# A change to a kernel

A Trainium2 kernel in raw Bass. Each change is traced through the code before it is run; then its result is given, and at the end why.

## The inputs

From the reference program:

~~~python
D_MODEL = 1024
BATCH = 1
SEQ = 256
DEPTH = 2
N_A_LAYERS = DEPTH // 2
N_B_LAYERS = DEPTH - N_A_LAYERS
HG_HEADS = 8
HG_DK = D_MODEL // HG_HEADS
HG_DV = D_MODEL // HG_HEADS
HG_KEY = HG_HEADS * HG_DK
HG_VAL = HG_HEADS * HG_DV
HG_CHUNK = 64
ATT_HEADS = 8
ATT_HD = D_MODEL // ATT_HEADS
ATT_SCALE = ATT_HD ** -0.5
MOBA_BLOCK = 256
MOBA_TOPK = 3
Q_CHUNK = 16
NUM_BUCKETS = 32
MAX_DISTANCE = 1024
N_GROUPS = 4
EXPERTS_PER_GROUP = 8
N_EXPERTS = N_GROUPS * EXPERTS_PER_GROUP
EXPERT_TOPK = 2
EXPERT_FF = D_MODEL // 2
ROW_BLOCK = 128
EPS = 1e-6
kernel_name = 'hgrn2_moba_yoco_hmoe'
_drawn_inputs = setup_inputs
def setup_inputs(seed: int = 0) -> dict:
    key = jax.random.key(seed)
    ks = jax.random.split(key, 24)
    def nrm(k, shape, scale):
        return jax.random.normal(k, shape, jnp.float32) * scale
    res = (2.0 * DEPTH) ** -0.5
    return {
        'x': nrm(ks[0], (BATCH, SEQ, D_MODEL), 1.0),
        'mix_norm': 1.0 + nrm(ks[1], (DEPTH, D_MODEL), 0.05),
        'ffn_norm': 1.0 + nrm(ks[2], (DEPTH, D_MODEL), 0.05),
        'hg_w_in': nrm(ks[3], (N_A_LAYERS, D_MODEL, 2 * HG_KEY + 2 * HG_VAL), D_MODEL ** -0.5),
        'hg_lb': nrm(ks[4], (N_A_LAYERS + 1, HG_KEY), 0.5),
        'hg_o_norm': 1.0 + nrm(ks[5], (N_A_LAYERS, HG_DV), 0.05),
        'hg_w_out': nrm(ks[6], (N_A_LAYERS, HG_VAL, D_MODEL), HG_VAL ** -0.5 * res),
        'kv_norm': 1.0 + nrm(ks[7], (D_MODEL,), 0.05),
        'w_kv': nrm(ks[8], (D_MODEL, 2 * ATT_HEADS * ATT_HD), D_MODEL ** -0.5),
        'k_norm': 1.0 + nrm(ks[9], (ATT_HD,), 0.05),
        'att_w_q': nrm(ks[10], (N_B_LAYERS, D_MODEL, ATT_HEADS * ATT_HD), D_MODEL ** -0.5),
        'q_norm': 1.0 + nrm(ks[11], (N_B_LAYERS, ATT_HD), 0.05),
        'att_w_o': nrm(ks[12], (N_B_LAYERS, ATT_HEADS * ATT_HD, D_MODEL), (ATT_HEADS * ATT_HD) ** -0.5 * res),
        'rel_bias': nrm(ks[13], (NUM_BUCKETS, ATT_HEADS), 0.5),
        'moe_w_group': nrm(ks[14], (DEPTH, D_MODEL, N_GROUPS), D_MODEL ** -0.5),
        'moe_b_group': nrm(ks[15], (DEPTH, N_GROUPS), 0.01),
        'moe_w_expert': nrm(ks[16], (DEPTH, D_MODEL, N_EXPERTS), D_MODEL ** -0.5),
        'moe_b_expert': nrm(ks[17], (DEPTH, N_EXPERTS), 0.01),
        'moe_w_in': nrm(ks[18], (DEPTH, N_EXPERTS, D_MODEL, 2 * EXPERT_FF), D_MODEL ** -0.5),
        'moe_w_out': nrm(ks[19], (DEPTH, N_EXPERTS, EXPERT_FF, D_MODEL), EXPERT_FF ** -0.5 * res),
    }
def setup_inputs(seed=0):
    import zlib
    import numpy as np
    out = dict(_drawn_inputs(seed))
    spreads = {}
    factors = {'kv_norm': 4.582,
     'k_norm': 8.0,
     'q_norm': 5.829,
     'moe_b_group': 6.703,
     'moe_b_expert': 5.332}
    for name, (base, spread) in spreads.items():
        noise = np.random.default_rng([zlib.crc32(name.encode()), seed]).standard_normal(out[name].shape)
        drawn = base * np.exp(spread * noise) if base else spread * noise
        out[name] = __import__('jax').numpy.asarray(drawn.astype(out[name].dtype))
    for name, factor in factors.items():
        out[name] = (out[name] * factor).astype(out[name].dtype)
    return out
~~~

## The kernel

This version passes the check below. Parts that the changes do not touch are left out, as marked.

~~~python
import concourse.bass as bass
from concourse import mybir
from contextlib import ExitStack
FP32 = mybir.dt.float32
I32 = mybir.dt.int32
U8 = mybir.dt.uint8
ALU = mybir.AluOpType
ACT = mybir.ActivationFunctionType
AX = mybir.AxisListType
P = 128
T = 256
TT = T // P
D = 1024
KD = D // P
H = 8
LEVELS = 7
NG, EG = 4, 8
E = NG * EG
FF = 512
KF = FF // P
EPS = 1e-6
QSCALE = float(P) ** -0.5
BLK = 64
CAP = 64
PAIRS = E // 2
RING = 8
UN = 4
ITERS = PAIRS // UN
TURNS = 6 * UN // RING
MIX0, MOE0 = 0, 10
MIX1 = MOE0 + 6 * PAIRS - 1
MOE1 = MIX1 + 8
MOE = [MOE0, MOE1]
NR = 3 * P
XR = 16
FIRST = P + 7 * KD + 2 * H
LATE = 404 + 2 * KD * (NG + E)
(POW_MIX0, _, POW_O, _, _, _, POW_FFN0, _, POW_MIX1, _, POW_K, POW_Q, POW_FFN1, _) = range(1, 15)
def build(nc, x, hg_w_in, hg_w_out, w_kv, att_w_q, att_w_o, rel_bias, moe_w_in, moe_w_out, c_first, c_late, c_masks, c_bucket, c_future, out):
    with ExitStack() as ctx:
        def sb(name, shape, dt=FP32):
            return ctx.enter_context(nc.sbuf_tensor(name, shape, dt))
        def sem(name):
            return ctx.enter_context(nc.semaphore(name))
        ctx.enter_context(nc.allow_non_contiguous_dma(reason="small vectors spread over partitions"))
        ps = ctx.enter_context(nc.psum_tensor("ps", [P, 8, 512], FP32))
        bias_dram = nc.dram_tensor("bias_scratch", (H, P * (NR + 1)), FP32, kind="Internal").ap()
# ... lines 48 to 52 left out
        before = late[:, 0:P]
        ones = sb("ones", [P, P])
        masks = sb("masks", [P, LEVELS + 1, P], U8)
        slot = late[:, P:P + BLK]
        prio = late[:, P + BLK:P + BLK + EG]
# ... lines 58 to 76 left out
        def region(i, k=1):
            return work[:, i:i + k, :].rearrange("p r n -> p (r n)")
        hT = region(0).rearrange("p (k t) -> p k t", t=T)
# ... lines 80 to 82 left out
        sdiag = region(4).rearrange("p (b t) -> p b t", t=P)
        scross = region(5)[:, 0:1024].rearrange("p (h t) -> p h t", t=P)
        t_odd = region(5)[:, 1024:2048]
        v_all = region(6).rearrange("p (a n) -> p a n", n=D)
        gate = region(7).rearrange("p (a n) -> p a n", n=D)
# ... lines 88 to 144 left out
        biasload, biasout = sem("bias_in"), sem("bias_out")
        setup = sem("memsets_done")
        dv = sem("dve_step")
# ... lines 148 to 154 left out
        f_done, f_exp, k_ready, q_done, q_ready = (sem(n) for n in ("f_done", "f_exp", "k_ready", "q_done", "q_ready"))
        lev_done, upd_ready, pred_done = sem("level_done"), sem("level_operands"), sem("level_scores")
        vg_done, v_ready, g_exp, gate_ready = (sem(n) for n in ("vg_done", "v_ready", "g_exp", "gate_ready"))
        cross_ready = sem("cross_ready")
# ... lines 159 to 185 left out
        def chunk(c):
            return ring[:, c % RING, :]
        def in_extra(r, it):
            return is_int(it, 0) and r == RING
        def last_pair(it, u):
            return is_int(it, ITERS - 1) and u == UN - 1
        def ring_chunk(layer, r, it):
            return MOE[layer] + r - (0 if is_int(it, 0) and r < RING else 1)
        def gate_or_up(layer, r, it):
            c = extra if in_extra(r, it) else chunk(ring_chunk(layer, r, it))
            return rows_view(c)
        def up_view(c):
            return chunk(c).rearrange("p (k n) -> p k n", n=512)
        def down_view(c):
            return chunk(c).rearrange("p (k n) -> p k n", n=D)
        def rows_view(c):
            return c.rearrange("p (k n) -> p k n", n=2 * FF)
        def rows_of(w, half):
            return w.rearrange("(p k) n -> p k n", k=KD)[:, half * (KD // 2):(half + 1) * (KD // 2), :]
        def down_rows(w):
            return w.rearrange("(p k) n -> p k n", k=KF)
        def over_pairs(eng, body):
            body(0)
            with eng.Fori(1, ITERS - 1) as it:
                body(it)
            body(ITERS - 1)
        def is_int(v, n):
            return type(v) is int and v == n
        block = ctx.enter_context(nc.Block())
        @block.sync
        def _(sp):
            for a in range(TT):
                sp.dma_start(xs[:, a, :], x[0, a * P:(a + 1) * P, :]).then_inc(x_in[a], 16)
            sp.dma_start(first[:], c_first).then_inc(first_in, 16)
            def expert_read(layer, r, it=0):
                q = layer * PAIRS + r // 6
                if r % 6 < 2:
                    return rows_done, it * UN + (q + 1)
                if r % 6 < 4:
                    return up_done, it * (2 * UN) + (2 * q + 2)
                return down_done, it * (2 * UN) + (2 * q + 2)
            def read(c):
                if c >= MOE1:
                    return expert_read(1, c - MOE1 + 1)
                if c >= MIX1:
                    return ((kq_done, 2), (kq_done, 4), (kq_done, 6), (kq_done, 8), (av_done, 2), (av_done, 4),
                            (pr_done, 7), (pr_done, 8))[c - MIX1]
                if c >= MOE0:
                    return expert_read(0, c - MOE0 + 1)
                return ((f_done, 2), (f_done, 4), (q_done, 2), (q_done, 4), (vg_done, 2), (vg_done, 4), (vg_done, 6),
                        (vg_done, 8), (pr_done, 3), (pr_done, 4))[c]
            def load(c, dst, src):
                if c >= RING:
                    sp.wait_ge(*read(c - RING))
                sp.dma_start(dst, src).then_inc(loaded[c % RING], 16)
            def load_expert(layer, r, dst, src, it):
                c = ring_chunk(layer, r, it)
                if in_extra(r, it):
                    if layer == 0:
                        sp.wait_ge(o_done, 4)
                        sp.wait_ge(og_ready, 2 * TT)
                    else:
                        sp.wait_ge(pv_done, 4)
                        sp.wait_ge(mx_ready, H)
                    sp.dma_start(dst, src).then_inc(extra_in, 16)
                    return
                if is_int(it, 0) and r < RING:
                    sp.wait_ge(*read(c - RING))
                elif is_int(it, 0) and r < 2 * RING + 1:
                    sp.wait_ge(*expert_read(layer, r - RING - 1, it))
                else:
                    sp.wait_ge(*expert_read(layer, r - RING, it))
                sp.dma_start(dst, src).then_inc(loaded[c % RING], 16)
            def cols(w, j):
                return w[:, j * 512:(j + 1) * 512].rearrange("(k p) n -> p k n", p=P)
            f_cols = cols(hg_w_in[0], 2)
            sp.dma_start(up_view(MIX0)[:, :, 0:256], f_cols[:, :, 0:256]).then_inc(part_in, 16)
            sp.dma_start(up_view(MIX0)[:, :, 256:512], f_cols[:, :, 256:512]).then_inc(loaded[MIX0 % RING], 16)
            load(MIX0 + 1, up_view(1), cols(hg_w_in[0], 3))
            sp.dma_start(rbw, rel_bias).then_inc(rb_in, 16)
            sp.dma_start(bucket, c_bucket).then_inc(rb_in, 16)
            sp.dma_start(future, c_future).then_inc(rb_in, 16)
            sp.dma_start(masks[:], c_masks).then_inc(masks_ld, 16)
            sp.dma_start(late[:], c_late).then_inc(late_in, 16)
            for c, j in enumerate((0, 1, 6, 7, 4, 5)):
                load(MIX0 + 2 + c, up_view(MIX0 + 2 + c), cols(hg_w_in[0], j))
            for j in range(2):
                load(MIX0 + 8 + j, up_view(MIX0 + 8 + j), cols(hg_w_out[0], j))
            def expert_chunk(layer, j, e, copy, c):
                if j < 4:
                    copy(rows_view(chunk(c)), rows_of(moe_w_in[layer, e], j // 2))
                else:
                    copy(down_view(c), down_rows(moe_w_out[layer, e]))
            def experts(layer):
                def load_next(r, it):
                    if in_extra(r, it):
                        load_expert(layer, r, gate_or_up(layer, r, it), rows_of(moe_w_in[layer, 2 + r % 2], 1), it)
                    else:
                        expert_chunk(layer, r % 6, it * (2 * UN) + (2 * (r // 6) + r % 2),
                                     lambda dst, src: load_expert(layer, r, dst, src, it), ring_chunk(layer, r, it))
                def body(it):
                    order = list(range(6 * UN))
                    if is_int(it, 0):
                        order = order[0:6] + [8] + order[6:8] + order[9:]
                    if is_int(it, ITERS - 1):
                        order = order[:-4]
                    for r in order:
                        load_next(r, it)
                    if is_int(it, ITERS - 1):
                        load_last(it)
                def load_last(it):
                    for r in (6 * UN - 4, 6 * UN - 2):
# ... lines 298 to 300 left out
                        for part in range(2):
                            for x2 in range(2):
                                e = E - 2 + x2
                                if r == 6 * UN - 4:
                                    ks = slice(part * (KD // 4), (part + 1) * (KD // 4))
                                    dst = rows_view(chunk(c + x2))[:, ks, :]
                                    src = rows_of(moe_w_in[layer, e], 1)[:, ks, :]
                                    part_in = up_part_in
                                else:
# ... lines 310 to 312 left out
                                    part_in = down_part_in
                                sp.dma_start(dst, src).then_inc(loaded[(c + x2) % RING] if part else part_in, 16)
                over_pairs(sp, body)
                over(layer)
# ... lines 317 to 339 left out
            sp.wait_ge(out_done, 16 * TT)
            sp.wait_ge(biasout, 16)
        @block.gpsimd
        def _(pool):
# ... lines 344 to 346 left out
            def root(i, c0, c1):
                pool.wait_ge(ms_ready, i)
                pool.tensor_tensor(rstd[:, c0:c1], ms[:, c0:c1], mhalf[:, c0:c1], ALU.pow).then_inc(rstd_ready, 1)
            def roots(i, n):
                for a in range(TT):
                    root(i + a, a * n, (a + 1) * n)
# ... lines 353 to 355 left out
            pool.dma_start(bias_dram.rearrange("h (p n) -> h p n", p=P)[:, :, 0:NR],
                           brow.unsqueeze(1).to_broadcast([H, P, NR])).then_inc(biasout, 16)
            for g in range(4):
                root(POW_O + g, 4 * g, 4 * g + 4)
            roots(POW_FFN0, 1)
            pool.wait_ge(biasout, 16)
            pool.wait_ge(up_done, 4)
            pool.dma_start(bias, bass.AP(bias_dram.tensor, P - 1, [[NR, P], [P * (NR + 1), H], [1, T]])).then_inc(biasload, 16)
# ... lines 364 to 369 left out
        def _(act):
            def transposed(n, a, bank, dsts):
                act.wait_ge(nt_done, 2 * n + 2)
                ts = slice(a * P, (a + 1) * P)
                for dst, w in dsts:
                    src = ps[:, bank + 1, :].rearrange("p (k t) -> p k t", t=P)
                    for j in range(4):
                        i = act.activation(dst[:, 4 + j, ts], src[:, j, :], ACT.Copy, scale=wcol[:, w, 4 + j:5 + j])
                    i.then_inc(hT_act, 1)
            act.wait_ge(x_in[1], 16)
            act.activation(xn[:, 1, :], xs[:, 1, :], ACT.Square, accum_out=ms[:, 1:2]).then_inc(x_squared, 1)
            act.wait_ge(first_in, 16)
            for a in range(TT):
                transposed(a, a, 4 + 2 * a, [(hT, 0)])
            act.wait_ge(lb_in, 1)
            act.activation(lbw[:, 2:4, :], lbw[:, 0:2, :], ACT.Exp).then_inc(lb_exp, 1)
            for hp in range(4):
                act.wait_ge(f_done, hp + 1)
                act.activation(f_all[:, hp * 512:(hp + 1) * 512], ps[:, hp, :], ACT.Exp, scale=-1.0).then_inc(f_exp, 1)
            for hp in range(4):
                act.wait_ge(q_done, hp + 1)
                act.activation(qp_all[:, hp * 512:(hp + 1) * 512], ps[:, 4 + hp, :], ACT.Copy,
                               scale=QSCALE).then_inc(q_ready, 1)
            for i in range(4):
                act.wait_ge(vg_done, i + 1)
                act.activation(gate[:, i % 2, (i // 2) * 512:(i // 2 + 1) * 512], ps[:, 4 + i, :], ACT.Exp,
                               scale=-1.0).then_inc(g_exp, 1)
            act.wait_ge(biasout, 16)
            for i in range(4):
                act.wait_ge(vg_done, 5 + i)
                act.copy(v_all[:, i % 2, (i // 2) * 512:(i // 2 + 1) * 512], ps[:, 4 + i, :]).then_inc(v_ready, 1)
            for g in range(4):
                if g == 2:
                    act.wait_ge(lev_done, 9)
                    act.wait_ge(upd_ready, 8)
                    act.copy(scross, ps[:, 0:2, :].rearrange("p b (h t) -> p (b h) t", t=P)).then_inc(cross_ready, 1)
                act.wait_ge(o_done, g + 1)
                act.activation(osq[:, g // 2, (g % 2) * 512:(g % 2 + 1) * 512], ps[:, 4 + g, :],
                               ACT.Square).then_inc(osq_done, 1)
            def oT_tile(n, a, dst):
                for b in range(2):
                    act.wait_ge(ot_done, 2 * n + b + 1)
                    act.copy(dst[:, 4 * b:4 * b + 4, a * P:(a + 1) * P],
                             ps[:, 2 * a + b, :].rearrange("p (k t) -> p k t", t=P)).then_inc(oT_ready, 1)
            for a in range(TT):
                oT_tile(a, a, oT)
            def weighted_columns(layer, buf, half, bank):
                for k in range(4):
                    i = act.activation(xgT[:, buf, 4 * half + k, :], ps[:, bank, k * P:(k + 1) * P], ACT.Copy,
                                       scale=wrow[:, layer, 4 * half + k:4 * half + k + 1])
                return i
            def over(layer):
# ... lines 422 to 424 left out
                with act.If(n > 1):
                    with act.Fori(1, n) as b:
                        with act.Fori(0, PAIRS) as q:
# ... lines 428 to 430 left out
                            weighted_columns(layer, 0, 1, 5)
                            act.copy(spread, ps[:, 0, 0:T]).then_inc(s["xg"], 1)
                            act.wait_ge(s["up"], v)
                            act.activation(en, ps[:, 6, :], ACT.Exp, scale=-1.0).then_inc(s["exp"], 1)
                            act.wait_ge(s["y"], v)
                            act.copy(y, ps[:, 6:8, :].rearrange("p b n -> p (b n)")).then_inc(s["ye"], 1)
                    act.wait_ge(s["end"], 1)
            def moe(layer):
                for a in range(TT):
                    transposed((2, 6)[layer] + a, a, 2 * a, [(hrT, 3 + layer)])
                act.wait_ge(gl_ready, layer + 1)
                act.activation(gex, gpr, ACT.Exp).then_inc(gl_exp, 1)
                act.wait_ge(el_ready, layer + 1)
                act.activation(e2, dd, ACT.Exp).then_inc(el_exp, 1)
                P0 = layer * PAIRS
                def first_gathered(half):
                    act.wait_ge(gat_done, 2 * layer + half + 1)
                    if layer:
                        act.wait_ge(up_done, 2 * P0)
                    weighted_columns(layer, 0, half, 7 if half else 4).then_inc(xg_ready, 1)
                def sorted_columns(k):
                    act.wait_ge(cg_done, KD * layer + k + 1)
                    act.activation(xc[:, k, :], ps[:, k % 4, :], ACT.Copy,
                                   scale=wrow[:, layer, k:k + 1]).then_inc(cg_ready, 1)
                def windows(it, u):
                    q = P0 + u
                    if is_int(it, 0) and u == 1:
                        act.wait_ge(cg_ready, KD * (layer + 1))
                        act.wait_ge(win_ready, layer + 1)
                    if not (type(it) is int and it * UN + q < 2):
                        act.wait_ge(up_done, it * (2 * UN) + 2 * (q - 1))
                    for x2 in range(2):
                        e = it * (2 * UN) + (2 * u + x2)
                        at = act.value_load(win[0:1, layer, bass.ds(e, 1)], min_val=0, max_val=2 * T - BLK)
                        act.copy(xgT[:, u % 2, :, x2 * BLK:(x2 + 1) * BLK],
                                 xc[:, :, bass.ds(at, BLK)]).then_inc(xg_ready, 1)
                def body(it):
                    for u in range(UN):
# ... lines 469 to 472 left out
                        if not (type(it) is int and it * UN + q < 1):
                            act.wait_ge(hid_ready, it * UN + q)
                        act.activation(en, ps[:, 6, :], ACT.Exp, scale=-1.0).then_inc(exp_done, 1)
                        if first:
                            for k in range(KD // 2):
# ... lines 478 to 480 left out
                        for half in range(2):
                            act.wait_ge(down_done, it * (2 * UN) + (2 * q + 1 + half))
                            if not (type(it) is int and it * UN + q < 1):
                                act.wait_ge(c_done, it * (2 * UN) + 2 * q)
                            act.copy(y[:, half * 512:(half + 1) * 512], ps[:, 6 + half, :]).then_inc(y_ready, 1)
                        if first:
                            for k in range(KD // 2, KD):
# ... lines 488 to 496 left out
            for i in range(8):
# ... lines 498 to 502 left out
                act.activation(dst[:, a, half * 512:(half + 1) * 512], ps[:, (i // 4) * 4 + 2 * a + half, :],
                               ACT.Square, scale=rstd[:, XR + a:XR + a + 1]).then_inc(sq_done, 1)
            def heads_T(i0, dst, w):
                for b in range(4):
                    act.wait_ge(tkq_done, i0 + b + 1)
                    act.activation(dst[:, 2 * b:2 * b + 2, :], ps[:, i0 + b, :].rearrange("p (k t) -> p k t", t=T),
                                   ACT.Copy, scale=kqcol[:, w:w + 1]).then_inc(kqT_ready, 1)
            def att_v(i):
                act.wait_ge(av_done, i + 1)
                act.activation(v_all[:, i % 2, (i // 2) * 512:(i // 2 + 1) * 512], ps[:, i, :], ACT.Copy,
                               scale=rstd[:, XR + i % 2:XR + i % 2 + 1]).then_inc(av_ready, 1)
            def head_exp(h):
                act.wait_ge(mx_ready, h + 1)
                act.activation(prob[:, h, 0:P], prob[:, h, 0:P], ACT.Exp, bias=nmax[:, h, 0:1],
                               accum_out=esum[:, h, 0:1])
                act.activation(prob[:, h, P:NR], prob[:, h, P:NR], ACT.Exp, bias=nmax[:, h, 1:2],
                               accum_out=esum[:, h, 1:2]).then_inc(ex_done, 1)
            def prob_T(h):
                act.wait_ge(pt_done, h + 1)
                act.copy(probT[:, h, :], ps[:, 4 + h % 4, 0:NR]).then_inc(pT_ready, 1)
            def heads_o(b):
                act.wait_ge(pv_done, b + 1)
                act.copy(oT[:, 2 * b:2 * b + 2, :], ps[:, b, :].rearrange("p (k t) -> p k t", t=T))\
                   .then_inc(oT_ready, 1)
# ... lines 527 to 545 left out
        def _(dve):
            steps = [0]
            def link(ins):
                steps[0] += 1
                ins.then_inc(dv, 1)
                dve.wait_ge(dv, steps[0])
            def mean_ready(c0, c1, width):
                dve.tensor_scalar(ms[:, c0:c1], ms[:, c0:c1], 1.0 / width, EPS, ALU.mult, ALU.add)\
                   .then_inc(ms_ready, 1)
            def rms(i, c0, c1, width, meanwhile=lambda: None):
                mean_ready(c0, c1, width)
                meanwhile()
                dve.wait_ge(rstd_ready, i)
            def transposed(n, a, bank, dsts):
                dve.wait_ge(nt_done, 2 * n + 1)
                ts = slice(a * P, (a + 1) * P)
                for dst, w in dsts:
                    src = ps[:, bank, :].rearrange("p (k t) -> p k t", t=P)
                    dve.tensor_tensor(dst[:, 0:4, ts], src, wcol[:, w, 0:4].unsqueeze(2).to_broadcast([P, 4, P]),
                                      ALU.mult).then_inc(hT_dve, 1)
            def norm(i, junk, dst, src, a, meanwhile=lambda: None):
                link(dve.tensor_tensor_reduce(out=junk[:, a, :], in0=xs[:, a, :], in1=xs[:, a, :], scale=1.0,
                                              scalar=0.0, op0=ALU.mult, op1=ALU.add, accum_out=ms[:, a:a + 1]))
                rms(i + a, a, a + 1, D, meanwhile)
                dve.tensor_scalar(dst, src, rstd[:, a:a + 1], None, ALU.mult).then_inc(xn_ready, 1)
            def norm_rows(i, a, meanwhile=lambda: None):
                norm(i, hn, hn_rows[:, a], xs[:, a, :].rearrange("p (q k) -> p q k", k=KD), a, meanwhile)
            def add_projection(n, a, half):
                dve.wait_ge(pr_done, 4 * n + 2 * a + half + 1)
                dst = xs[:, a, half * 512:(half + 1) * 512]
                dve.tensor_tensor(dst, dst, ps[:, 4 + 2 * a + half, :], ALU.add).then_inc(x_added, 1)
                dve.wait_ge(x_added, 4 * n + 2 * a + half + 1)
            def projected_and_normed(n, i):
                add_projection(n, 0, 0)
                add_projection(n, 0, 1)
                norm_rows(i, 0)
                transposed((2, 6)[n], 0, 0, [(hrT, 3 + n)])
                add_projection(n, 1, 0)
                add_projection(n, 1, 1)
                norm_rows(i, 1, lambda: transposed((2, 6)[n] + 1, 1, 2, [(hrT, 3 + n)]))
# ... lines 586 to 605 left out
            for hp in range(4):
                sl = slice(hp * 512, (hp + 1) * 512)
                dve.wait_ge(f_exp, hp + 1)
                link(dve.tensor_scalar(f_all[:, sl], f_all[:, sl], 1.0, None, ALU.add))
                link(dve.reciprocal(f_all[:, sl], f_all[:, sl]))
                for h in (2 * hp, 2 * hp + 1):
                    hs = slice(h * T, (h + 1) * T)
                    i = dve.tensor_scalar(f_all[:, hs], f_all[:, hs], lbw[:, 1, h:h + 1], lbw[:, 0, h:h + 1],
                                          ALU.mult, ALU.add)
# ... lines 615 to 620 left out
            def level(l):
                dve.wait_ge(lev_done, l + 1)
                m = 1 << l >> 1
                if l == 0:
                    dve.tensor_tensor(qp_all, qp_all, f_all, ALU.mult).then_inc(upd_ready, 1)
                else:
                    t_now, t_next = (f_all, t_odd) if l % 2 else (t_odd, f_all)
                    tv = t_now[:, 0:2048 // m].rearrange("p (b two) -> p b two", two=2)
                    qv = qp_all.rearrange("p (b two m) -> p b two m", two=2, m=m)
                    kv = ks_all.rearrange("p (b two m) -> p b two m", two=2, m=m)
                    nb = 2048 // (2 * m)
                    dve.tensor_tensor(qv[:, :, 1, :], qv[:, :, 1, :],
                                      tv[:, :, 0].unsqueeze(2).to_broadcast([P, nb, m]), ALU.mult)
                    dve.tensor_tensor(kv[:, :, 0, :], kv[:, :, 0, :],
                                      tv[:, :, 1].unsqueeze(2).to_broadcast([P, nb, m]), ALU.mult)\
                       .then_inc(upd_ready, 1)
                    if l < LEVELS:
                        link(dve.tensor_tensor(t_next[:, 0:nb], tv[:, :, 0], tv[:, :, 1], ALU.mult))
                dve.copy_predicated(sdiag, masks[:, l:l + 1, :].to_broadcast([P, 2 * H, P]),
                                    ps[:, 0:4, :].rearrange("p b (h t) -> p (b h) t", t=P)).then_inc(pred_done, 1)
                dve.wait_ge(upd_ready, l + 1)
                dve.wait_ge(pred_done, l + 1)
            def silu_gate(i):
                gv = gate[:, i % 2, (i // 2) * 512:(i // 2 + 1) * 512]
                dve.wait_ge(g_exp, i + 1)
                link(dve.tensor_scalar(gv, gv, 1.0, None, ALU.add))
                link(dve.reciprocal(gv, gv))
                link(dve.tensor_tensor(gv, ps[:, 4 + i, :], gv, ALU.mult))
                g3 = gv.rearrange("p (h n) -> p h n", n=P)
                dve.tensor_tensor(g3, g3, onorm.unsqueeze(1).to_broadcast([P, 4, P]), ALU.mult)\
                   .then_inc(gate_ready, 1)
            dve.wait_ge(masks_ld, 16)
            dve.wait_ge(late_in, 16)
            link(dve.tensor_scalar(kqcol[:, 2:3], kqcol[:, 1:2], QSCALE, None, ALU.mult))
            dve.wait_ge(setup, 3)
            dve.wait_ge(q_ready, 4)
            dve.wait_ge(k_ready, 4)
            for l in range(LEVELS + 1):
                level(l)
                if l < 4:
                    silu_gate(l)
            dve.wait_ge(gate_ready, 4)
            def o_squares(g):
                dve.wait_ge(osq_done, g + 1)
                link(dve.tensor_reduce(ms[:, 4 * g:4 * g + 4], osq[:, g // 2, (g % 2) * 512:(g % 2 + 1) * 512]
                                       .rearrange("p (h n) -> p h n", n=P), AX.X, ALU.add))
                mean_ready(4 * g, 4 * g + 4, P)
            for a in range(TT):
                o_squares(2 * a)
                o_squares(2 * a + 1)
                for g in (2 * a, 2 * a + 1):
                    dve.wait_ge(rstd_ready, POW_O + g)
                    for j in range(4):
                        h = 4 * (g % 2) + j
                        i = dve.scalar_tensor_tensor(og[:, a, h * P:(h + 1) * P], ps[:, 4 + g, j * P:(j + 1) * P],
                                                     rstd[:, 4 * g + j:4 * g + j + 1], gate[:, a, h * P:(h + 1) * P],
                                                     ALU.mult, ALU.mult)
                    i.then_inc(og_ready, 1)
            projected_and_normed(0, POW_FFN0)
            def router(layer):
# ... lines 681 to 685 left out
                def b(v, n):
                    return v.unsqueeze(2).to_broadcast([P, TT, n])
                def one_hot(dst, tmp, v, mx, n):
                    link(dve.tensor_reduce(mx, v, AX.X, ALU.max))
                    link(dve.tensor_tensor(tmp, v, b(mx, n), ALU.is_equal))
                    link(dve.tensor_tensor(tmp, tmp, prio[:, 0:n].unsqueeze(1).to_broadcast([P, TT, n]), ALU.mult))
                    link(dve.tensor_reduce(ss, tmp, AX.X, ALU.max))
                    link(dve.tensor_tensor(dst, tmp, b(ss, n), ALU.is_equal))
                one_hot(goh, gpr, lg[:, :, 0:NG], gmx, NG)
                dve.tensor_tensor(gpr, lg[:, :, 0:NG], b(gmx, NG), ALU.subtract).then_inc(gl_ready, 1)
                link(dve.tensor_tensor(tmp32, lg[:, :, NG:].rearrange("p a (g e) -> p a g e", g=NG),
                                       goh.unsqueeze(3).to_broadcast([P, TT, NG, EG]), ALU.mult))
                link(dve.tensor_reduce(es, tmp32.rearrange("p a g e -> p a e g"), AX.X, ALU.add))
                one_hot(oh1, pr8, es, m1, EG)
# ... lines 700 to 728 left out
            def passes(layer):
                dve.wait_ge(count_done, layer + 1)
                link(dve.tensor_reduce(cmx, ps[:, 6, 0:E], AX.X, ALU.max))
                for j in range(1, 4):
                    i = dve.tensor_scalar(nblf[:, j:j + 1], cmx, float(j * CAP), None, ALU.is_gt)
                link(i)
                link(dve.tensor_reduce(nblf[:, 0:1], nblf[:, 1:4], AX.X, ALU.add))
                dve.tensor_scalar(nblk[:, layer:layer + 1], nblf[:, 0:1], 1.0, None, ALU.add).then_inc(nblk_ready, 1)
# ... lines 737 to 743 left out
                def each(v):
                    return v.unsqueeze(1).to_broadcast([P, TT, E])
# ... lines 746 to 807 left out
            def build_pick(q, signal):
                ins = dve.tensor_tensor(pick, pos[:, q].unsqueeze(3).to_broadcast([P, TT, 2, BLK]),
                                        slot.unsqueeze(1).unsqueeze(1).to_broadcast([P, TT, 2, BLK]),
                                        ALU.is_equal)
                ins.then_inc(signal, 1)
# ... lines 813 to 833 left out
                def spread_out(it, u):
                    q = P0 + u
                    dve.wait_ge(st_done, it * UN + (q + 1))
                    if not (type(it) is int and it * UN + q < 1):
                        dve.wait_ge(c_done, it * (2 * UN) + 2 * q)
                    dve.tensor_copy(spread, ps[:, 4, 0:T]).then_inc(s_ready, 1)
                def pick_for(it, u):
                    q = P0 + u
                    if is_int(it, 0) and u == 1:
                        dve.wait_ge(gat_done, 2 * (layer + 1))
                    if not (type(it) is int and it * UN + q < 1):
                        dve.wait_ge(pickw_ready, it * UN + q)
                    build_pick(it * UN + u, pick_ready)
                def weigh(it, u):
                    q = P0 + u
                    dve.wait_ge(pick_ready, it * UN + (q + 1))
                    if not (type(it) is int and it * UN + q < 1):
                        dve.wait_ge(st_done, it * UN + q)
                    dve.tensor_tensor(pickw, pick, wgt[:, it * UN + u].unsqueeze(3).to_broadcast([P, TT, 2, BLK]),
                                      ALU.mult).then_inc(pickw_ready, 1)
# ... lines 854 to 856 left out
                def body(it):
                    for u in range(UN):
                        last = last_pair(it, u)
                        weigh(it, u)
                        if not last:
                            pick_for(it, u + 1)
                        silu(it, u)
                        spread_out(it, u)
# ... lines 865 to 921 left out
        def _(pe):
            def mm(o, l, r, start=True, stop=True):
                return pe.matmul(o, l, r, start=start, stop=stop)
            def tr(o, i):
                return pe.transpose(o, i, ident)
            def arrived(c, it=0):
                pe.wait_ge(loaded[c % RING], it * (16 * TURNS) + 16 * (c // RING + 1))
            def transposes(n, a, bank, src):
                for k in range(KD):
                    i = tr(ps[:, bank + k // 4, (k % 4) * P:(k % 4 + 1) * P], src[:, a, k * P:(k + 1) * P])
                    if k % 4 == 3:
                        i.then_inc(nt_done, 1)
            def hT_ready(n):
                pe.wait_ge(hT_dve, n)
                pe.wait_ge(hT_act, n)
            def project(c, lhs, bank, a, signal):
                arrived(c)
                for k in range(KD):
                    i = mm(ps[:, bank, :], lhs[:, k, a * P:(a + 1) * P], up_view(c)[:, k, :], k == 0, k == KD - 1)
                i.then_inc(signal, 1)
            pe.wait_ge(first_in, 16)
# ... lines 943 to 945 left out
            hT_ready(2)
            for j, (signal, bank0) in enumerate(((f_done, 0), (q_done, 4))):
                for hp in range(4):
                    c = MIX0 + 2 * j + hp // 2
                    if j == 0 and hp == 0:
                        pe.wait_ge(part_in, 16)
                    else:
                        arrived(c)
                    if j == 1 and hp == 3:
                        pe.wait_ge(rb_ready, 1)
                    for h in (2 * hp, 2 * hp + 1):
                        for k in range(KD):
                            i = mm(ps[:, bank0 + hp, (h % 2) * T:(h % 2 + 1) * T],
                                   up_view(c)[:, k, (h % 4) * P:(h % 4 + 1) * P], hT[:, k, :], k == 0, k == KD - 1)
                    i.then_inc(signal, 1)
                    if j == 0 and hp == 1:
                        pe.wait_ge(rb_in, 16 * 3)
                        mm(ps[0:H, 7, 0:NR], rbw, bucket).then_inc(rb_done, 1)
            q3 = qp_all.rearrange("p (h t) -> p h t", t=T)
            k3 = ks_all.rearrange("p (h t) -> p h t", t=T)
            pe.wait_ge(k_ready, 4)
            pe.wait_ge(q_ready, 4)
            for l in range(LEVELS + 1):
                if l:
                    pe.wait_ge(upd_ready, l)
                    pe.wait_ge(pred_done, l)
                for h in range(H):
                    for a in range(TT):
                        b = 2 * h + a
                        i = mm(ps[:, b // 4, (b % 4) * P:(b % 4 + 1) * P], k3[:, h, a * P:(a + 1) * P],
                               q3[:, h, a * P:(a + 1) * P])
                i.then_inc(lev_done, 1)
                if l >= 4:
                    pe.wait_ge(gate_ready, l - 3)
                project(MIX0 + 4 + l // 2, hT, 4 + l % 4, l % 2, vg_done)
            pe.wait_ge(upd_ready, LEVELS + 1)
            pe.wait_ge(pred_done, LEVELS + 1)
            pe.wait_ge(v_ready, 4)
            for a in range(TT):
                if a:
                    for h in range(H):
                        i = mm(ps[:, h // 4, (h % 4) * P:(h % 4 + 1) * P], k3[:, h, 0:P], q3[:, h, P:T])
                    i.then_inc(lev_done, 1)
                    pe.wait_ge(cross_ready, 1)
                for h in range(H):
                    o = ps[:, 4 + 2 * a + h // 4, (h % 4) * P:(h % 4 + 1) * P]
                    if a:
                        mm(o, scross[:, h, :], v_all[:, 0, h * P:(h + 1) * P], True, False)
                    i = mm(o, sdiag[:, 2 * h + a, :], v_all[:, a, h * P:(h + 1) * P], a == 0, True)
                    if h % 4 == 3:
                        i.then_inc(o_done, 1)
            def out_and_router(layer, n, c, lhs):
                for i in range(4):
                    a, half = i // 2, i % 2
                    if layer == 0 and half == 0:
                        if a:
                            pe.wait_ge(oT_ready, 2)
# ... lines 1003 to 1008 left out
                        pe.wait_ge(oT_ready, 2 * a + 2)
                    project(c + half, lhs, 4 + i, a, pr_done)
                    if i == 2:
                        pe.wait_ge(x_added, 4 * layer + 2)
# ... lines 1013 to 1017 left out
            def router(layer, a):
                for k in range(KD):
                    if k == 0:
                        pe.wait_ge(hT_dve, (3, 9)[layer] + a)
                    if k == KD // 2:
                        pe.wait_ge(hT_act, (3, 9)[layer] + a)
                    i = mm(ps[:, 4, a * (NG + E):(a + 1) * (NG + E)], hrT[:, k, a * P:(a + 1) * P],
                           wr[:, layer, k, :], k == 0, k == KD - 1)
                if a == TT - 1:
                    i.then_inc(rt_done, 1)
            out_and_router(0, 2, MIX0 + 8, oT)
            def gather(q, bank, half, signal):
                for k in range(4):
                    for a in range(TT):
                        i = mm(ps[:, bank, k * P:(k + 1) * P], hn[:, a, (4 * half + k) * P:(4 * half + k + 1) * P],
                               pick[:, a].rearrange("p e s -> p (e s)"), a == 0, a == TT - 1)
                if signal is not None:
                    i.then_inc(signal, 1)
                return i
            def up(weights, half, buf, gate_up, ks):
                for k in ks:
                    for x2 in range(2):
                        rows = slice(x2 * BLK, (x2 + 1) * BLK)
                        i = mm(ps[rows, 6 + gate_up, :], xgT[:, buf, 4 * half + k, rows],
                               weights[x2][:, k, gate_up * 512:(gate_up + 1) * 512],
                               half == 0 and k == 0, half == 1 and k == KD // 2 - 1)
                return i
            def hidden_T(bank, signal):
                for k in range(KF):
                    i = tr(ps[:, bank, k * P:(k + 1) * P], hid[:, k * P:(k + 1) * P])
                i.then_inc(signal, 1)
            def down(c, half, signal):
                for k in range(KF):
                    for x2 in range(2):
                        rows = slice(x2 * BLK, (x2 + 1) * BLK)
                        i = mm(ps[rows, 6 + half, :], hidT[:, k, rows],
                               down_view(c + x2)[:, k, half * 512:(half + 1) * 512], k == 0, k == KF - 1)
                if signal is not None:
                    i.then_inc(signal, 1)
            def spread_T(bank, signal):
                for a in range(TT):
                    i = tr(ps[:, bank, a * P:(a + 1) * P], pickw[:, a].rearrange("p e s -> p (e s)"))
                if signal is not None:
                    i.then_inc(signal, 1)
# ... lines 1062 to 1092 left out
            def moe(layer):
                pe.wait_ge(asg_ready, layer + 1)
                mm(ps[:, 5, 0:E], before, asg[:, 0, :])
                mm(ps[:, 5, E:2 * E], ones[:], asg[:, 0, :], True, False)
                mm(ps[:, 5, E:2 * E], before, asg[:, 1, :], False, True).then_inc(pos_done, 1)
                mm(ps[:, 6, 0:E], ones[:], asg[:, 0, :], True, False)
                mm(ps[:, 6, 0:E], ones[:], asg[:, 1, :], False, True).then_inc(count_done, 1)
                mm(ps[0:E, 0, 0:P], asg[:, 0, :], ones[:], True, False)
                mm(ps[0:E, 0, 0:P], asg[:, 1, :], ones[:], False, True).then_inc(countT_done, 1)
                P0 = layer * PAIRS
                pe.wait_ge(xn_ready, (4, 8)[layer])
# ... lines 1104 to 1108 left out
                pe.wait_ge(countT_ready, layer + 1)
                mm(ps[:, 1, 0:E], countT, before[0:E, 0:E]).then_inc(first_done, 1)
                def sorted_gather(ks):
                    for k in ks:
                        if k == 0:
                            pe.wait_ge(place_ready, layer + 1)
                        if k >= 4:
                            pe.wait_ge(cg_ready, KD * layer + k - 3)
                        for a in range(TT):
                            i = mm(ps[:, k % 4, :], hn[:, a, k * P:(k + 1) * P], place[:, a, :], a == 0, a == TT - 1)
                        i.then_inc(cg_done, 1)
                def combine(it, u, start, stop):
                    q = P0 + u
                    pe.wait_ge(s_ready, it * UN + (q + 1))
                    for a in range(TT):
                        for half in range(2):
                            if a == 0:
                                pe.wait_ge(y_ready, it * (2 * UN) + (2 * q + 1 + half))
                            i = mm(ps[:, 2 * a + half, :], spread[:, a * P:(a + 1) * P],
                                   y[:, half * 512:(half + 1) * 512], start, stop)
                        i.then_inc(c_done, 1)
                def body(it):
                    for u in range(UN):
# ... lines 1132 to 1134 left out
                        first = is_int(it, 0) and u == 0
                        pe.wait_ge(xg_ready, it * (2 * UN) + (2 * q + (1 if first else 2)))
                        for half in range(2):
                            r = 6 * u + 2 * half
# ... lines 1139 to 1204 left out
            def heads_transposes(src, bank0, n0):
                for a in range(TT):
                    pe.wait_ge(kqn_ready, n0 + a + 1)
                    if a == 0:
                        pe.wait_ge(kqn_ready, n0 + 2)
                    for h in range(H):
                        i = tr(ps[:, bank0 + h // 2, (h % 2) * T + a * P:(h % 2) * T + (a + 1) * P],
                               src[:, a, h * P:(h + 1) * P])
                        if a and h % 2:
                            i.then_inc(tkq_done, 1)
            def att_v(i):
                pe.wait_ge(kqT_ready, i + 1)
                project(MIX1 + 4 + i // 2, hkvT, i, i % 2, av_done)
            def scores(h):
                if h >= 4:
                    pe.wait_ge(mx_ready, h - 3)
                bank = 4 + h % 4
                mm(ps[:, bank, 0:P], qT[:, h, 0:P], kT[:, h, 0:P])
                mm(ps[:, bank, P:NR], qT[:, h, P:T], kT[:, h, :]).then_inc(sc_done, 1)
            def probs_T(h):
                pe.wait_ge(pn_ready, h + 1)
                if h < 4:
                    pe.wait_ge(mx_ready, h + 5)
                else:
                    pe.wait_ge(pT_ready, h - 3)
                for j in range(3):
                    i = tr(ps[:, 4 + h % 4, j * P:(j + 1) * P], prob[:, h, j * P:(j + 1) * P])
                i.then_inc(pt_done, 1)
            def probs_v(b):
                pe.wait_ge(pT_ready, 2 * b + 2)
                for h in (2 * b, 2 * b + 1):
                    o = (h % 2) * T
                    mm(ps[:, b, o:o + T], v_all[:, 0, h * P:(h + 1) * P], probT[:, h, 0:T], True, False)
                    i = mm(ps[:, b, o + P:o + T], v_all[:, 1, h * P:(h + 1) * P], probT[:, h, T:NR], False, True)
                i.then_inc(pv_done, 1)
# ... lines 1240 to 1261 left out
_INS = ['x', 'hg_w_in', 'hg_w_out', 'w_kv', 'att_w_q', 'att_w_o', 'rel_bias', 'moe_w_in', 'moe_w_out']
# ... lines 1263 to 1266 left out
    masks = np.zeros((P, LEVELS + 1, P), np.uint8)
    masks[i, 0, i] = 1
# ... lines 1269 to 1278 left out
    def spread(a):
        return np.broadcast_to(a, (P, a.shape[-1]))
    def columns(a):
        return a.reshape(KD, P).T
# ... lines 1283 to 1300 left out
def kernel(**inputs):
# ... lines 1302 to 1306 left out
    def give(name, a):
        arrays[name] = a
        args.append(nc.dram_tensor(name, a.shape, mybir.dt.from_np(a.dtype), kind="ExternalInput").ap())
# ... lines 1310 to 1313 left out
    args.append(nc.dram_tensor("out_0", (1, T, D), FP32, kind="ExternalOutput").ap())
# ... lines 1315 to 1318 left out
~~~

## The check

Each version is built for the chip and then run in the instruction-level simulator with its race detector on. The run must end, and the outputs must be finite and agree with the reference within bounds. A version can fail by a data race, a semaphore race, a deadlock, NaN or inf, wrong values, a read of memory that it has not written, or a refusal by the build. The simulator fills memory that was never written with NaN and refuses most reads of bytes that still belong to an earlier tile.

## Change 1, to the kernel above

~~~diff
--- before.py
+++ after.py
@@ -20,6 +20,7 @@
 KF = FF // P
 EPS = 1e-6
 QSCALE = float(P) ** -0.5
+VG = [(1, 0), (0, 0), (1, 1), (0, 1), (1, 2), (1, 3), (0, 2), (0, 3)]
 BLK = 64
 CAP = 64
 PAIRS = E // 2
@@ -232,7 +233,7 @@
                             (pr_done, 7), (pr_done, 8))[c - MIX1]
                 if c >= MOE0:
                     return expert_read(0, c - MOE0 + 1)
-                return ((f_done, 2), (f_done, 4), (q_done, 2), (q_done, 4), (vg_done, 2), (vg_done, 4), (vg_done, 6),
+                return ((f_done, 2), (f_done, 4), (q_done, 2), (q_done, 4), (vg_done, 3), (vg_done, 4), (vg_done, 6),
                         (vg_done, 8), (pr_done, 3), (pr_done, 4))[c]
             def load(c, dst, src):
                 if c >= RING:
@@ -267,7 +268,7 @@
             sp.dma_start(future, c_future).then_inc(rb_in, 16)
             sp.dma_start(masks[:], c_masks).then_inc(masks_ld, 16)
             sp.dma_start(late[:], c_late).then_inc(late_in, 16)
-            for c, j in enumerate((0, 1, 6, 7, 4, 5)):
+            for c, j in enumerate((0, 1, 6, 4, 7, 5)):
                 load(MIX0 + 2 + c, up_view(MIX0 + 2 + c), cols(hg_w_in[0], j))
             for j in range(2):
                 load(MIX0 + 8 + j, up_view(MIX0 + 8 + j), cols(hg_w_out[0], j))
@@ -390,14 +391,15 @@
                 act.wait_ge(q_done, hp + 1)
                 act.activation(qp_all[:, hp * 512:(hp + 1) * 512], ps[:, 4 + hp, :], ACT.Copy,
                                scale=QSCALE).then_inc(q_ready, 1)
-            for i in range(4):
-                act.wait_ge(vg_done, i + 1)
-                act.activation(gate[:, i % 2, (i // 2) * 512:(i // 2 + 1) * 512], ps[:, 4 + i, :], ACT.Exp,
-                               scale=-1.0).then_inc(g_exp, 1)
-            act.wait_ge(biasout, 16)
-            for i in range(4):
-                act.wait_ge(vg_done, 5 + i)
-                act.copy(v_all[:, i % 2, (i // 2) * 512:(i // 2 + 1) * 512], ps[:, 4 + i, :]).then_inc(v_ready, 1)
+            for l, (kind, i) in enumerate(VG):
+                half = slice((i // 2) * 512, (i // 2 + 1) * 512)
+                act.wait_ge(vg_done, l + 1)
+                if kind:
+                    act.activation(gate[:, i % 2, half], ps[:, 4 + l % 4, :], ACT.Exp, scale=-1.0).then_inc(g_exp, 1)
+                else:
+                    if i == 0:
+                        act.wait_ge(biasout, 16)
+                    act.copy(v_all[:, i % 2, half], ps[:, 4 + l % 4, :]).then_inc(v_ready, 1)
             for g in range(4):
                 if g == 2:
                     act.wait_ge(lev_done, 9)
@@ -636,8 +638,14 @@
                        .then_inc(upd_ready, 1)
                     if l < LEVELS:
                         link(dve.tensor_tensor(t_next[:, 0:nb], tv[:, :, 0], tv[:, :, 1], ALU.mult))
-                dve.copy_predicated(sdiag, masks[:, l:l + 1, :].to_broadcast([P, 2 * H, P]),
-                                    ps[:, 0:4, :].rearrange("p b (h t) -> p (b h) t", t=P)).then_inc(pred_done, 1)
+                scored = ps[:, 0:4, :].rearrange("p b (h t) -> p (b h) t", t=P)
+                if l == 0:
+                    dve.copy_predicated(sdiag, masks[:, 0:1, :].to_broadcast([P, 2 * H, P]), scored).then_inc(pred_done, 1)
+                else:
+                    def odd(v):
+                        return v.rearrange("p b (n two m) -> p b n two m", two=2, m=m)[:, :, :, 1, :]
+                    dve.copy_predicated(odd(sdiag), odd(masks[:, l:l + 1, :]).to_broadcast([P, 2 * H, P // (2 * m), m]),
+                                        odd(scored)).then_inc(pred_done, 1)
                 dve.wait_ge(upd_ready, l + 1)
                 dve.wait_ge(pred_done, l + 1)
             def silu_gate(i):
@@ -645,7 +653,7 @@
                 dve.wait_ge(g_exp, i + 1)
                 link(dve.tensor_scalar(gv, gv, 1.0, None, ALU.add))
                 link(dve.reciprocal(gv, gv))
-                link(dve.tensor_tensor(gv, ps[:, 4 + i, :], gv, ALU.mult))
+                link(dve.tensor_tensor(gv, ps[:, 4 + VG.index((1, i)) % 4, :], gv, ALU.mult))
                 g3 = gv.rearrange("p (h n) -> p h n", n=P)
                 dve.tensor_tensor(g3, g3, onorm.unsqueeze(1).to_broadcast([P, 4, P]), ALU.mult)\
                    .then_inc(gate_ready, 1)
@@ -657,8 +665,8 @@
             dve.wait_ge(k_ready, 4)
             for l in range(LEVELS + 1):
                 level(l)
-                if l < 4:
-                    silu_gate(l)
+                if l and VG[l - 1][0]:
+                    silu_gate(VG[l - 1][1])
             dve.wait_ge(gate_ready, 4)
             def o_squares(g):
                 dve.wait_ge(osq_done, g + 1)
@@ -969,18 +977,22 @@
                 if l:
                     pe.wait_ge(upd_ready, l)
                     pe.wait_ge(pred_done, l)
+                def asked(v):
+                    return v if l == 0 else v.rearrange("p (n two m) -> p n two m", two=2, m=1 << (l - 1))[:, :, 1, :]
                 for h in range(H):
                     for a in range(TT):
                         b = 2 * h + a
-                        i = mm(ps[:, b // 4, (b % 4) * P:(b % 4 + 1) * P], k3[:, h, a * P:(a + 1) * P],
-                               q3[:, h, a * P:(a + 1) * P])
+                        i = mm(asked(ps[:, b // 4, (b % 4) * P:(b % 4 + 1) * P]), k3[:, h, a * P:(a + 1) * P],
+                               asked(q3[:, h, a * P:(a + 1) * P]))
                 i.then_inc(lev_done, 1)
+                kind, i = VG[l]
                 if l >= 4:
-                    pe.wait_ge(gate_ready, l - 3)
-                project(MIX0 + 4 + l // 2, hT, 4 + l % 4, l % 2, vg_done)
+                    pe.wait_ge(gate_ready if VG[l - 4][0] else v_ready, VG[l - 4][1] + 1)
+                project(MIX0 + 4 + 2 * (i // 2) + (1 - kind), hT, 4 + l % 4, i % 2, vg_done)
             pe.wait_ge(upd_ready, LEVELS + 1)
             pe.wait_ge(pred_done, LEVELS + 1)
             pe.wait_ge(v_ready, 4)
+            pe.wait_ge(gate_ready, 4)
             for a in range(TT):
                 if a:
                     for h in range(H):
~~~

### Trace

1. The diff, hunk by hunk.
   - A module constant `VG` lists eight (kind, i) projections, kind 1 gate and kind 0 value.
   - `read(4)` becomes `(vg_done, 3)`; it was 2.
   - The SP load order of columns for chunks 2 to 7 becomes 0, 1, 6, 4, 7, 5.
   - ACT merges its gate-exp and value-copy loops into one over `VG`, using banks `4 + l % 4`, `gate`, `v_all`, `g_exp`, `v_ready`, `biasout`.
   - DVE `copy_predicated` for l > 0 touches only odd half-blocks of `sdiag`, `masks` and banks 0 to 3.
   - `silu_gate` takes its bank from `VG.index`, and its call moves to one level later.
   - PE score matmuls for l > 0 use the odd query columns only. Projections follow `VG`, with bank-reuse waits on `gate_ready` or `v_ready`. A final `pe.wait_ge(gate_ready, 4)` is added.

2. Do the chunks hold the columns that PE expects? The chunk is `MIX0 + 4 + 2 * (i // 2) + (1 - kind)`. Gate 0 and 1 use chunk 4, value 0 and 1 use chunk 5, gate 2 and 3 use chunk 6, value 2 and 3 use chunk 7. The loads place column group 6 in chunk 4, 4 in 5, 7 in 6, 5 in 7. The old code projected 6 and 7 for gate, 4 and 5 for value. The halves agree.

3. Is a ring slot reloaded before its last read? By level, the chunks are 4, 5, 4, 5, 6, 6, 7, 7. The last reads are l=2 for chunk 4 (`vg_done` 3), l=3 for chunk 5 (4), l=5 for chunk 6 (6), l=7 for chunk 7 (8). `read` gives 3, 4, 6, 8. The value 2 would have been too early under the new order; the hunk raises it exactly as far as needed.

4. PSUM banks of the projections: l = 0..7 use 4, 5, 6, 7, 4, 5, 6, 7.
   - l=0..3 overwrite the q banks; `pe.wait_ge(q_ready, 4)` precedes the loop.
   - l=4, bank 4, previous tenant gate 0, read by ACT exp and by the DVE multiply: the wait is `gate_ready >= 1`. That increment sits on the last op of `silu_gate(0)`, after the linked PSUM read, which itself waited on `g_exp` 1.
   - l=5, bank 5, tenant value 0: `v_ready >= 1`, ACT being its only reader.
   - l=6, bank 6, gate 1: `gate_ready >= 2`.
   - l=7, bank 7, value 1: `v_ready >= 2`.
   The counts map to indices because both gates and values appear in `VG` in order 0, 1, 2, 3.

5. Does DVE read the same banks? `VG.index((1, i)) % 4` gives 0, 2, 0, 1 for i = 0..3 (indices 0, 2, 4, 5), so banks 4, 6, 4, 5. PE wrote gates at l = 0, 2, 4, 5 to 4, 6, 4, 5. They agree.

6. After the levels, the output matmuls write banks 4 and 5 for a=0, and 6 and 7 for a=1. Banks 4 and 5 last held gate 2 and gate 3, read by ACT and DVE; the new `pe.wait_ge(gate_ready, 4)` covers these. Banks 6 and 7 last held value 2 and 3, covered by `v_ready, 4`. The suspicion of a late gate read colliding with `o` closes there.

7. Can the engines wait in a circle? The DVE calls are: after `level(1)` silu 0, after `level(3)` silu 1, after `level(5)` silu 2, after `level(6)` silu 3; four in all, so `gate_ready` reaches 4.
   - PE at l=4 asks `gate_ready` 1. DVE supplies it after `level(1)`, which needs `lev_done` 2 only.
   - PE at l=6 asks 2, supplied after `level(3)`, which needs `lev_done` 4 only.
   - Silu 2 waits `g_exp` 3, which needs `vg_done` 5, issued at PE l=4. Reaching it needs `gate_ready` 1 and earlier levels.
   - Silu 3 waits `g_exp` 4, which needs `vg_done` 6 from l=5. PE at l=5 needs `v_ready` 1, from ACT after `vg_done` 2 and `biasout`. DVE at that point has passed `level(6)`, whose `lev_done` 7 PE gives after its l=5 projection.
   No cycle appears.

8. The earlier `biasout` wait now also precedes gate 1's exp. The Pool DMA on `biasout` reads `brow`; the lines just before it are left out. PE waits `rb_ready` before q head pair 3, so the bias row's PSUM step is already past. The later Pool waits (`POW_O` roots, `up_done`) stand after that DMA on the queue. Nothing printed makes the DMA depend on a gate or value.

9. `v_all` (region 6) is now written from `vg_done` 2 instead of 5. Who else holds region 6? Region declarations at lines 80 to 82 and 88 to 144 are left out. Between levels 1 and 4 the printed accesses are `hT` in region 0, `sdiag` in region 4, `t_odd` in region 5, `gate` in region 7, `f_all`, `ks_all`, `qp_all`. The bias row, the plausible tenant given the wait, is still guarded by `act.wait_ge(biasout, 16)` before the first copy. In-order ACT extends the guard to the other copies.

10. Are the odd half-blocks the right ones? At level l, m = `1 << l >> 1`, and PE uses `1 << (l - 1)`: 1 at l=1, 8 at l=4, 64 at l=7, the same. The score tile has keys on partitions and queries on the free axis. The updates multiply q where two=1 and k where two=0 with the same m, so a level's valid pairs have a key in the even half and a query in the odd half. The lines filling `masks` for l > 0 are left out; under this recurrence an even query has no causal pair at that level. Values at even queries were predicated off before and are skipped now.

11. Could stale PSUM be read? At l=0 all 2048 columns are written. At l=4 the matmul writes columns 8..15, 24..31, and so on of each 128; `odd(scored)` reads exactly those. The Trainium skill's PSUM page says `first_mm` clears written bits over the bank, not data, and each score is a single-matmul group, so neighbouring tiles in the bank keep their scores. `sdiag` elements never predicated rely on the initial memset awaited through `setup, 3`, as before.

12. Operand forms. `asked(out)` and `asked(rhs)` are both [128, n, m] with n·m = 64, within one bank; at l=1 it is [128, 64, 1] with step 2. Strided PSUM output is slower by the skill's PSUM page, not illegal. `copy_predicated` has [128, 16, n, m] in all three operands: three free dims, the same count as `build_pick` gives a DVE op. The mask's step 0 lies on the size-1 dim broadcast to 16, and its dtype stays U8. Partition dims remain dim 0. Its elements are 16·64 = 1024 on each side.

13. Ordering of q, k and score banks. PE level l+1 still waits `upd_ready` and `pred_done` l+1, and DVE `level(l)` still waits `lev_done` l+1. After level 7, the cross scores use full tiles behind `pred_done` 8. `lev_done` 9 still comes from the cross group, since the loop gives 8. Python names: `i` is rebound by `kind, i = VG[l]` only after `i.then_inc(lev_done, 1)`.

14. Weighing. Chunk contents, slot reuse, bank reuse and semaphore counts all close on printed lines. The riskiest new access is the output matmul into banks 4 and 5 after gates 2 and 3, closed by `pe.wait_ge(gate_ready, 4)`. Next comes the earlier write of `v_all`, closed as far as printed by `biasout`. Residual doubt lies in the left-out region map and in builder acceptance of the three-free-dim predicate. The forecast is a pass.

Verdict before the run: it passes the check (chance of passing: 87 in 100).

### Result

The version passed the check. It also gave the right result on a Trainium2 chip.

## Why change 1 passed

A near version failed with a data race:

~~~text
PsumBankConflict: PSUM bank conflict (core 0): PE WRITE(ps) and the earlier DVE READ(ps) both use PSUM bank 6, partitions 0-31, and nothing orders them: the earlier instruction is DVE instruction #80 and engine PE is only synchronized with DVE instructions through #77.
Prior Instruction I-2481 : DVE TensorTensor wait:S[dve_step]>=36 out=[dt.float32@work_set+15872:[[16384, 128], [1, 512]]] in=[dt.float32@ps_set+3072:[[4096, 128], [1, 512]], dt.float32@work_set+15872:[[16384, 128], [1, 512]]] op=AluOpType.mult  update:S[dve_step]++1
[cut]
~~~

From that version to this one (the hunks that bear on the fault; 2 others are left out):

~~~diff
--- before.py
+++ after.py
@@ -21,4 +21,5 @@
 EPS = 1e-6
 QSCALE = float(P) ** -0.5
+VG = [(1, 0), (0, 0), (1, 1), (0, 1), (1, 2), (1, 3), (0, 2), (0, 3)]
 BLK = 64
 CAP = 64
@@ -652,5 +654,5 @@
                 link(dve.tensor_scalar(gv, gv, 1.0, None, ALU.add))
                 link(dve.reciprocal(gv, gv))
-                link(dve.tensor_tensor(gv, ps[:, 4 + 2 * (i % 2), :], gv, ALU.mult))
+                link(dve.tensor_tensor(gv, ps[:, 4 + VG.index((1, i)) % 4, :], gv, ALU.mult))
                 g3 = gv.rearrange("p (h n) -> p h n", n=P)
                 dve.tensor_tensor(g3, g3, onorm.unsqueeze(1).to_broadcast([P, 4, P]), ALU.mult)\
@@ -664,6 +666,6 @@
             for l in range(LEVELS + 1):
                 level(l)
-                if l % 2:
-                    silu_gate(l // 2)
+                if l and VG[l - 1][0]:
+                    silu_gate(VG[l - 1][1])
             dve.wait_ge(gate_ready, 4)
             def o_squares(g):
@@ -984,13 +986,12 @@
                                asked(q3[:, h, a * P:(a + 1) * P]))
                 i.then_inc(lev_done, 1)
+                kind, i = VG[l]
                 if l >= 4:
-                    if l % 2:
-                        pe.wait_ge(v_ready, l // 2 - 1)
-                    else:
-                        pe.wait_ge(gate_ready, l // 2 - 1)
-                project(MIX0 + 4 + 2 * (l // 4) + l % 2, hT, 4 + l % 4, l // 2 % 2, vg_done)
+                    pe.wait_ge(gate_ready if VG[l - 4][0] else v_ready, VG[l - 4][1] + 1)
+                project(MIX0 + 4 + 2 * (i // 2) + (1 - kind), hT, 4 + l % 4, i % 2, vg_done)
             pe.wait_ge(upd_ready, LEVELS + 1)
             pe.wait_ge(pred_done, LEVELS + 1)
             pe.wait_ge(v_ready, 4)
+            pe.wait_ge(gate_ready, 4)
             for a in range(TT):
                 if a:
~~~

The easiest place to break is the handover of the gate banks to the output matmuls, because DVE still multiplies `ps` by the gate after ACT's exp. The near version called `silu_gate(3)` after `level(7)`. It read bank 6 through `4 + 2 * (i % 2)`, while PE waited before the output loop only for `upd_ready` and `pred_done` 8 and `v_ready` 4; the later `cross_ready` wait is on an ACT copy that does not wait for this read. The message names a DVE TensorTensor mult, #80, reading bank 6, with PE synchronized only through #77. Counting back over the reciprocal and the add, #77 is likely level 7's `copy_predicated`. The PE write is likely the a=1 output matmul.

In this version gate 3 sits in bank 5. `silu_gate(VG[l - 1][1])` runs it after `level(6)`, so its linked PSUM read finishes before level 7's `pred_done` 8, which PE awaits. `pe.wait_ge(gate_ready, 4)` orders the same reads directly. Bank 6 now holds gate 1, freed by `gate_ready` 2 before l=6, then value 2, freed by `v_ready` 4. The rule is the message's: two engines on one bank and partitions need an order. The Trainium skill's PSUM page states the same collision rule by bank and quadrant. Which of the two changes would suffice alone is not run; by the printed lines either orders gate 3.

The trace in hindsight. The forecast was right. Step 6 decided it, with steps 4 and 5 fixing the bank tenants. It credits `pe.wait_ge(gate_ready, 4)` for banks 4 and 5; that wait is sufficient, but `pred_done` 8 already follows `silu_gate(3)` on DVE, which the trace left out.

Step 1 is false in "its call moves to one level later": the calls went from after levels 0, 1, 2, 3 to after levels 1, 3, 5, 6, so by 1, 2, 3 and 3. Step 7 has the right levels.

Steps 8, 9 and 10 rested partly on left-out lines: the bias row's producer, the region map and the mask contents. The pass settles those doubts and the builder's acceptance of the three-free-dim predicate for this version.

To carry over. When work on PSUM banks is reordered between engines, find the last reader of each bank on every engine and check that the next PE writer waits, directly or through the later signal of another engine that itself waited, on a signal carried by that read, or by a later compute instruction or drain of its engine, not merely on an earlier signal of the same engine.
